# A change to a kernel

A Trainium2 kernel in Tile. Each change is traced through the code before it is run; then its result is given, and at the end why.

## The inputs

From the reference program:

~~~python
D_MODEL = 1024
BATCH = 1
SEQ = 1024
DEPTH = 2
DEC_BATCH = 8
DEC_SEQ = 4
PAST_LEN = 1024
PAGE_SIZE = 128
HEAD_DIM = 64
SB_HEADS = 8
SB_WIDTH = SB_HEADS * HEAD_DIM
SB_BIAS_INIT = -6.0
LRU_WIDTH = D_MODEL // 2
LRU_BLOCKS = 8
LRU_BLOCK_W = LRU_WIDTH // LRU_BLOCKS
CONV_W = 4
RGLRU_C = 8.0
DIL_HEADS = D_MODEL // HEAD_DIM
DIL_WIDTH = DIL_HEADS * HEAD_DIM
DIL_PAIRS = ((128, 1), (512, 4), (2048, 16))
DIL_MAX_WINDOW = 2048
D_FF = 4 * D_MODEL
REL_BUCKETS = 32
REL_MAX_DIST = 2048
Q_BLOCK = 128
NORM_EPS = 1e-6
N_EVEN = (DEPTH + 1) // 2
N_ODD = DEPTH // 2
AB_IN_WIDTH = 3 * SB_WIDTH + 2 * LRU_WIDTH
kernel_name = 'hybrid_sb_rglru_dilated_decode_step'
~~~

The reference program's inputs, by name, type and shape:

~~~text
x_prompt: float32 [1, 1024, 1024]
x_sample: float32 [8, 4, 1024]
cache_sb_k: float32 [1, 80, 128, 8, 64]
cache_sb_v: float32 [1, 80, 128, 8, 64]
state_conv: float32 [1, 8, 3, 512]
state_lru: float32 [1, 8, 512]
cache_dil_k: float32 [1, 8, 1024, 16, 64]
cache_dil_v: float32 [1, 8, 1024, 16, 64]
page_table: int32 [8, 8]
rel_bias: float32 [32, 16]
norm_mix: float32 [2, 1024]
norm_ffn: float32 [2, 1024]
norm_final: float32 [1024]
w_in_ab: float32 [1, 1024, 2560]
sb_bias: float32 [1, 8]
conv_w: float32 [1, 4, 512]
conv_b: float32 [1, 512]
lru_wa: float32 [1, 8, 64, 64]
lru_ba: float32 [1, 512]
lru_wx: float32 [1, 8, 64, 64]
lru_bx: float32 [1, 512]
lru_lambda: float32 [1, 512]
w_out_ab: float32 [1, 1024, 1024]
w_in_c: float32 [1, 1024, 3072]
w_out_c: float32 [1, 1024, 1024]
w_ff1: float32 [2, 1024, 4096]
w_ff2: float32 [2, 4096, 1024]
~~~

## The kernel

This version passes the check below. Parts that the changes do not touch are left out, as marked.

~~~python
from contextlib import ExitStack
from functools import partial
from heapq import heappop, heappush
import numpy as np
import concourse.bass as bass
import concourse.tile as tile
from concourse import mybir
F = mybir.dt.float32
R = mybir.dt.float32r
I32 = mybir.dt.int32
AF = mybir.ActivationFunctionType
OP = mybir.AluOpType
PSUM = bass.MemoryType.PSUM
DRAM = bass.MemoryType.DRAM
D = 1024
SEQ = 1024
NS = 32
NT = SEQ + NS
CW = NT // 3
HD = 64
SBH = 8
DLH = 16
LRU = 512
FF = 4096
EPS = 1e-6
NEG = -1e30
NV = 1160
PKW = 308
DBG = False
SQ2PI2 = 1.5957691216057308
def f32(ap):
    return ap.bitcast(F)
class Later:
    def __init__(self, fn, args):
        self.fn, self.args = fn, args
    def run(self):
        fn, self.fn = self.fn, None
        if fn:
            fn(*self.args)
class Trunk:
# ... lines 41 to 67 left out
    def passed(self, n):
        self.pe += n
        while self.due and self.due[0][0] <= self.pe:
            heappop(self.due)[2].run()
    def mm(self, out, w, x, start, stop):
        self.nc.tensor.matmul(out, w, x, start=start, stop=stop)
        n = int(np.prod(x.shape[1:]))
        self.passed(n if x.dtype == R else 4 * n)
    def tr(self, out, x, ident):
        self.nc.tensor.transpose(out, x, ident)
        self.passed(2 * x.shape[0])
    def after(self, cols, fn, *args):
        t = Later(fn, args)
        self.n += 1
        heappush(self.due, (self.pe + cols, self.n, t))
        return t
    def settle(self):
        while self.due:
            heappop(self.due)[2].run()
    def nm(self, s):
        self.n += 1
        return f"{s}_{self.n}"
    def pool(self, name, bufs=1, space=None, side=None):
        kw = {} if space is None else {"space": space}
        if side is not None:
            kw["side"] = side
        if space is None:
            kw["reuse_waits"] = "tile"
        return self.tc.tile_pool(name=name, bufs=bufs, **kw)
    def ps(self, shape, tag, bufs):
        return self.psum.tile(shape, F, name=self.nm(tag), tag=tag, bufs=bufs)
    def mm_ps(self, shape):
        return self.ps(shape, "mm", self.nmm)
    def qk_ps(self, shape):
        return self.ps(shape, "tr", 4)
    def tr_ps(self, shape):
        return self.ps(shape, "tr", 4)
    def sz_ps(self, shape):
        return self.ps(shape, "sz", 1)
    def pv_ps(self, shape):
        return self.ps(shape, "pv", 1)
    def load_w(self, src, kb, cols):
        s, h, l = (self.wp.tile([128, kb, cols], d, name=self.nm("w"), tag="w", bufs=5) for d in (F, R, R))
        self.nc.sync.dma_start(s, src)
        return s, h, l
    def split_w(self, s, h, l):
        kb = h.shape[1]
        for c in (slice(0, kb // 2), slice(kb // 2, kb)):
            self.nc.scalar.activation(h[:, c], s[:, c], AF.Copy)
        self.nc.gpsimd.tensor_sub(l, s, f32(h))
    def weights(self, src, kb, cols, wait=0):
        w = self.load_w(src, kb, cols)
        self.after(wait, self.split_w, *w) if wait else self.split_w(*w)
        return w[1:]
    def mm3(self, ps, terms):
        n = len(terms)
        for i, (wh, wl, xh, xl) in enumerate(terms):
            mm = self.mm
            mm(ps, wh, xh, start=i == 0, stop=False)
            mm(ps, wh, xl, start=False, stop=False)
            mm(ps, wl, xh, start=False, stop=i == n - 1)
            if i % self.grain == self.grain - 1 and i < n - 1:
                yield 0, 0
    def new_x(self):
        xh = [self.xp.tile([128, NT], R, name=self.nm("xh"), tag="xh", bufs=8) for _ in range(8)]
        xl = [self.xp.tile([128, NT], R, name=self.nm("xl"), tag="xl", bufs=8) for _ in range(8)]
        return xh, xl
    def norm_block(self, k, h, g, st, s):
        nc = self.nc
        if "acc" not in st:
            st["acc"] = self.hp.tile([128, NT], F, name=self.nm("acc"), tag="acc", bufs=1)
# ... lines 139 to 144 left out
        else:
            sq = self.hp.tile([128, NT], F, name=self.nm("sq"), tag="sq", bufs=2)
            nc.scalar.activation(sq[:, s], h[:, s], AF.Square)
            (nc.vector if k == 7 else nc.gpsimd).tensor_add(st["acc"][:, s], st["acc"][:, s], sq[:, s])
    def norm_done(self, h, g, st):
        def done(m, s):
            if m == 7:
                self.norm_block(m, h[m], g, st, s)
            elif s.stop == NT:
                self.norm_block(m, h[m], g, st, slice(0, NT))
        return done
    def norm_finish(self, st):
        acc = st["acc"]
        rstd = st["rstd"] = self.rp.tile([128, NT], F, name=self.nm("rstd"), tag="rstd", bufs=1)
        def sums():
            ps = self.tr_ps([128, 9])
            for t in range(9):
                n = 128 if t < 8 else NS
                self.mm(ps[:n, t:t + 1], acc[:, t * 128:t * 128 + n], self.ones[:, 0:1],
                                 start=True, stop=True)
            r = self.rsqrt(ps)
            st["ready"].append(self.after(self.wnorm[1], self.spread_rstd, r, rstd))
        st["ready"] = [self.after(self.wnorm[0], sums)]
        return rstd
    def spread_rstd(self, r, rstd):
        nc = self.nc
        for c in range(3):
            pb = self.tr_ps([128, 384])
            w = 0
            for t in range(3 * c, 3 * c + 3):
                n = 128 if t < 8 else NS
                self.mm(pb[:, w:w + n], r[:n, t:t + 1].to_broadcast([n, 128]),
                                 self.ident[:n, :n], start=True, stop=True)
                w += n
            nc.scalar.activation(rstd[:, c * 384:c * 384 + w], pb[:, :w], AF.Copy)
    def rsqrt(self, ps, last=True):
        nc = self.nc
        c = ps.shape[1]
        m, r, t = (self.sm.tile([128, 9], F, name=self.nm(n), tag=n, bufs=2)[:, :c] for n in ("ms", "rs", "rt"))
# ... lines 184 to 195 left out
    def run(self):
        tc, nc = self.tc, self.nc
        with ExitStack() as es:
            self.cp = es.enter_context(self.pool("cst"))
            self.sm = es.enter_context(self.pool("small"))
            self.rp = es.enter_context(self.pool("rstd"))
            self.xp = es.enter_context(self.pool("xsp"))
            self.wp = es.enter_context(self.pool("wgt"))
            self.dp = es.enter_context(self.pool("scr", space=DRAM))
            self.psum = es.enter_context(self.pool("psum", space=PSUM))
            self.consts()
            self.hs = [self.dp.tile([8, 128, NT], F, name=f"hs{l}") for l in range(2)]
            self.mix = [self.dp.tile([8, 128, NT], F, name=f"mix{l}") for l in range(2)]
            with self.pool("h0") as hp:
                self.hp = hp
                st = self.load_x(self.hs[0])
                self.consts2()
            st = self.layer0(st, st["rstd"])
            self.layer1(st, st["rstd"])
    def consts(self):
        nc, cp = self.nc, self.cp
        self.ident = cp.tile([128, 128], F, name="ident")
        nc.sync.dma_start(self.ident, self.i["c_id"])
        self.ones = cp.tile([128, 2], F, name="ones")
        nc.vector.memset(self.ones, 1.0)
        self.g = cp.tile([128, 5, 8], F, name="gcol")
        self.vec = cp.tile([128, 4, 40], F, name="vec")
    def consts2(self):
        nc, cp = self.nc, self.cp
        self.pk = cp.tile([128, PKW], F, name="pk")
# ... lines 226 to 234 left out
        self.sbb = cp.tile([128, 2 * SBH], F, name="sbb")
# ... lines 236 to 238 left out
        self.pt = cp.tile([1, 64], I32, name="pt")
        nc.sync.dma_start(self.pt, self.i["page_table"].rearrange("(o b) n -> o (b n)", o=1))
        self.sbr = cp.tile([128, 2], F, name="sbr")
# ... lines 242 to 245 left out
    def load_x(self, hs):
        nc, hp = self.nc, self.hp
        xt = [hp.tile([128, D], F, name=f"xt{t}") for t in range(8)]
        xs = hp.tile([NS, D], F, name="xs")
        gr = hp.tile([8, D], F, name="grow")
        vr = hp.tile([40, LRU], F, name="vrow")
# ... lines 252 to 272 left out
        ss = hp.tile([128, 9], F, name="ss")
        nc.vector.memset(ss, 1.0)
        def square(t, x):
            n = x.shape[0]
            sq = hp.tile([128, D], F, name=self.nm("sq"), tag="sq", bufs=2)
            if t % 2:
                nc.vector.tensor_tensor_reduce(sq[:n], x, x, 1.0, 0.0, OP.mult, OP.add, accum_out=ss[:n, t:t + 1])
            else:
                nc.scalar.activation(sq[:n], x, AF.Square, accum_out=ss[:n, t:t + 1])
# ... lines 282 to 284 left out
        h = [hp.tile([128, NT], F, name=f"h{k}") for k in range(8)]
        def block(k, c, p, n):
            g = self.g[:, 0, k:k + 1]
            hi, lo = st["xh"][k][:, c], st["xl"][k][:, c]
            nc.scalar.activation(hi, p, AF.Copy, scale=g)
            if n % 2:
                nc.scalar.activation(h[k][:, c], p, AF.Copy)
            else:
                nc.vector.tensor_copy(h[k][:, c], p)
            nc.vector.scalar_tensor_tensor(lo, p, g, f32(hi), op0=OP.mult, op1=OP.subtract)
        for half in range(2):
# ... lines 296 to 300 left out
            if half == 0:
# ... lines 302 to 306 left out
                st["rstd"] = self.rp.tile([128, NT], F, name=self.nm("rstd"), tag="rstd", bufs=1)
# ... lines 308 to 317 left out
    def project(self, st, w, evac):
        wh, wl = w
        for c in range(3):
            s = slice(c * CW, (c + 1) * CW)
            ps = self.mm_ps([128, CW])
            yield from self.mm3(ps, [(wh[:, k], wl[:, k], st["xh"][k][:, s], st["xl"][k][:, s]) for k in range(8)])
            for t in st.get("ready", ()):
                t.run()
            evac(ps, s)
            yield 0, 0
    def lru_weights(self, j):
        col = (3 + j % 2) * 512 + j // 2 * 128
        return self.weights(self.i["w_in_ab"][0].rearrange("(k p) f -> p k f", p=128)[:, :, col:col + 128], 8, 128)
    def lru_phase(self, st, rstd):
        nc = self.nc
        V = self.vec
        with self.pool("lru") as lp:
            def T(tag, bufs=2, dtype=F, shape=(128, NT)):
                return lp.tile(list(shape), dtype, name=self.nm(tag), tag=tag, bufs=bufs)
# ... lines 337 to 387 left out
    def lru_conv(self, f, xr, oc, T):
        nc = self.nc
        V = self.vec[:, f]
# ... lines 391 to 406 left out
    def lru_block(self, f, g, xc, bd, sp4, tiny, oc, T):
        nc = self.nc
        V = self.vec[:, f]
# ... lines 410 to 456 left out
        def load(u):
            w = self.load_w(win[:, :, units[u][2]:units[u][2] + 128], 8, 128)
            return w, self.after(14000, self.split_w, *w)
# ... lines 460 to 465 left out
            def ev(ps, s):
                if s.start == 0:
                    pp[nme] = T(nme)
                if nme == "q32":
                    nc.vector.scalar_tensor_tensor(pp[nme][:, s], ps, 1.0 / 8, rstd[:, s], op0=OP.mult, op1=OP.mult)
                else:
                    nc.vector.tensor_mul(pp[nme][:, s], ps, rstd[:, s])
# ... lines 473 to 475 left out
    def split_pair(self, pp, T, rev):
# ... lines 477 to 480 left out
        ka, kb = (T(n, dtype=R, shape=(128, SEQ)) for n in ("ka", "kb"))
        def cut(t, lo, c, back=False):
            w = t[lo:lo + 64, c:c + 512].rearrange("p (a b) -> p a b", b=128)
            return w[:, :, ::-1] if back and rev else w
        def split_q(c, x, qh):
            nc.scalar.activation(cut(qh, x, c), cut(q, x, c, True), AF.Copy)
            nc.vector.tensor_copy(cut(qh, 64 - x, c), f32(cut(qh, x, c)))
            nc.gpsimd.tensor_sub(cut(ql, x, c), cut(q, x, c, True), f32(cut(qh, x, c)))
        def split_k(c, x, kh):
            nc.scalar.activation(cut(kh, x, c), cut(k, x, c), AF.Copy)
            nc.vector.tensor_sub(cut(kh, 64 - x, c), cut(k, x, c), f32(cut(kh, x, c)))
# ... lines 492 to 500 left out
        N = slice(SEQ, NT)
        def split_s(h, l, src):
            nc.scalar.activation(h, src[:, N], AF.Copy)
            nc.vector.tensor_sub(l, src[:, N], f32(h))
# ... lines 505 to 535 left out
    def qk_mm(self, ps, pp, h, i, c0, c1):
        for t in pp["split"]:
            t.run()
        qs = slice(i * 128, (i + 1) * 128)
        q, k = (pp["qa"], pp["ka"]) if h == 0 else (pp["qb"], pp["kb"])
        r = slice(h * 64, h * 64 + 64)
        self.mm(ps[:, :c1 - c0], q[:, qs], k[:, c0:c1], start=True, stop=False)
        self.mm(ps[:, :c1 - c0], pp["ql"][r, qs], k[r, c0:c1], start=False, stop=True)
    def transposed(self, T, g, kp, w, rev):
# ... lines 545 to 553 left out
        hi = T("u", dtype=R, shape=(128, 512)).rearrange("p (a b) -> p a b", a=2)
        lo = T("u", dtype=R, shape=(128, 512)).rearrange("p (a b) -> p a b", a=2)
# ... lines 556 to 568 left out
        def low():
            for a in lows:
                nc.vector.tensor_sub(*a)
        return hi, lo, self.after(600, low)
    def weighted(self, p, pp, T, done, h, g, kp, hi, lo, ready):
        nc = self.nc
        ready.run()
# ... lines 576 to 590 left out
            def out():
                nc.vector.tensor_add(o, pv[0:64, :], o)
                self.after(1000, done, p, slice(h * 64, h * 64 + 64), slice(g * 256, (g + 1) * 256), o)
            self.after(1000, out)
    def s_tile(self, T, i):
        return T("sa", shape=(128, 768), bufs=2) if i // 2 % 2 == 0 else T("sb", shape=(128, 1024), bufs=2)
# ... lines 597 to 607 left out
        def rest():
            nc.gpsimd.tensor_mul(s[:, n - 128:n], s[:, n - 128:n], self.tri)
            nc.vector.tensor_tensor_scan(f[:, :n][:, ::-1], f[:, :n][:, ::-1],
                                         self.ms[:, SEQ - n:][:, ::-1], 1.0, OP.mult, OP.max)
            (nc.gpsimd if i % 2 else nc.vector).tensor_mul(s[:, :n - 1], s[:, :n - 1], f[:, 1:n])
# ... lines 613 to 628 left out
    def manual(self):
        return self.tc.manual_schedule(engines={mybir.EngineType.PE, mybir.EngineType.SP, mybir.EngineType.Pool, })
    def heads(self, pairs, q_step, k_step, v_step, T, rev, done, lag):
        late = []
        def flush(n):
            while len(late) > n:
                late.pop(0)()
                yield 0, 0
        def group(p, pp, h, g, w):
            for kp in range(g + 1):
                for t in w:
                    t[1].run()
                part = self.transposed(T, g, kp, [t[0] for t in w], rev)
                yield 700, 0
                late.append(partial(self.weighted, p, pp, T, done, h, g, kp, *part))
                yield from flush(lag)
# ... lines 645 to 666 left out
    def layer0(self, st, rstd):
# ... lines 668 to 671 left out
        with self.pool("smp0") as sp, self.pool("qkv0") as qkv:
            self.lru_phase(st, rstd)
            def TS(tag, bufs=1, dtype=F, shape=(128, NT)):
                return sp.tile(list(shape), dtype, name=self.nm(tag), tag=tag, bufs=bufs)
            smp = {n: TS(n, dtype=R, shape=(128, 4, NS)) for n in ("qsh", "qsl", "ksh", "ksl")}
            smp.update({n: TS(n, dtype=R, shape=(NS, 512)) for n in ("vsh", "vsl")})
            ats = TS("ats", shape=(128, 4, NS))
            with self.pool("pair0") as pool:
                def T(tag, bufs=1, dtype=F, shape=(128, NT)):
                    if tag == "u":
                        bufs = 18
                    po = qkv if tag in ("q32", "k32", "v32") else pool
                    return po.tile(list(shape), dtype, name=self.nm(tag), tag=tag, bufs=bufs)
                self.ms = T("ms", shape=(128, SEQ))
                self.tri = T("tri", shape=(128, 128))
                nc.gpsimd.memset(self.ms, 0.0)
                nc.sync.dma_start(self.ms[:, SEQ - 128:], self.i["c_mask"])
                nc.vector.tensor_scalar(self.tri, self.ms[:, SEQ - 128:], -1.0, 1.0, op0=OP.mult, op1=OP.add)
# ... lines 690 to 696 left out
                def k_step(p, pp):
                    return self.kv_out(pp, T, p, "k32", ko, kos)
                def v_step(p, pp):
                    return self.kv_out(pp, T, p, "v32", vo, vos)
                def done(p, r, c, o):
                    if p < 3:
                        nc.sync.dma_start(self.mix[0][p][r, c], o)
                    else:
                        if not last:
                            last.append(T("v32"))
                        nc.sync.dma_start(last[0][r, c], o)
                    parts[p] += 1
                def x(tag, dtype=F, shape=(128, NT)):
                    return self.xp.tile(list(shape), dtype, name=self.nm("x"), tag=tag, bufs=8)
                def load(k, wait=0):
# ... lines 712 to 714 left out
                    r = []
                    e = nc.vector if k % 2 else nc.gpsimd
                    for c in (slice(0, 512), slice(512, SEQ)):
                        if k < 3:
                            raw = T("u", shape=(128, 512))
                            nc.sync.dma_start(raw, self.mix[0][k][:, c])
                        else:
                            raw = last[0][:, c]
                        r += [self.after(wait, nc.scalar.activation, a[:, c], raw, AF.Copy),
                              self.after(wait + 2000, e.tensor_sub, b[:, c], raw, f32(a[:, c]))]
                    return r
                def load_lru(k):
                    a, b, raw = (x(t, d) for t, d in (("xh", R), ("xl", R), (("xh", "xl")[k % 2], F)))
                    ops[0][k], ops[1][k] = a, b
                    nc.sync.dma_start(raw, self.mix[0][k])
                    wait = self.wraw
                    return [self.after(wait, nc.scalar.activation, a, raw, AF.Copy),
                            self.after(wait + 3000, (nc.vector if k % 2 else nc.gpsimd).tensor_sub, b, raw, f32(a))]
                att = self.heads(pps, lambda p, pp, h, i: self.sb_scores(pp, T, h, 2 * p + h, i),
                                 k_step, v_step, T, False, done, 2)
                proj = self.projections(st, rstd, win, 512, pps, T)
                with self.manual():
                    self.interleave((proj, 1))
                    for p in range(4):
                        self.split_pair(pps[p], T, False)
                        if p < 3:
                            self.interleave((att, 103.5 if p else 83.5), (proj, 76))
                    sample = self.sb_samples(smp, pps[3], ats, T, x, load, lambda: first.append(
                        self.out_w(self.i["w_out_ab"][0], range(4), 0, 9000)))
                    early = self.early_out(0, self.i["w_out_ab"][0], ops, range(4, 8),
# ... lines 745 to 749 left out
            for k in range(4):
                self.split(ops, k, slice(0, 128), slice(SEQ, NT), ats[:, k])
        with self.pool("hres0", side="right") as self.hr:
            return self.finish_layer(0, ops, self.i["w_out_ab"][0], range(4), first[0])
    def reload_h(self, l):
        h = []
        for k in range(8):
            t = self.hr.tile([128, NT], F, name=self.nm("h"), tag="h", bufs=8)
            self.nc.sync.dma_start(t, self.hs[l][k])
            h.append(t)
        return h
# ... lines 761 to 765 left out
        def load(m):
            w = self.load_w(wout[:, ks[0]:ks[0] + n, m * 128:(m + per) * 128], n, per * 128)
            return w, self.after(14000 * per if m else wait - 6000, self.split_w, *w)
        hm = {}
        def resid(m):
            if m < 8:
                hm[m] = T(tags[m % len(tags)])
                nc.sync.dma_start(hm[m], self.hs[l][m])
        def store(m):
            nc.sync.dma_start(self.hs[l][m], hm[m])
# ... lines 776 to 799 left out
    def split(self, ops, k, r, c, src):
        hi, lo = ops[0][k][r, c], ops[1][k][r, c]
        self.nc.scalar.activation(hi, src, AF.Copy)
        self.nc.vector.tensor_sub(lo, src, f32(hi))
    def add_to(self, h, m):
        def ev(ps, s):
            self.nc.vector.tensor_add(h[m][:, s], ps, h[m][:, s])
        return ev
# ... lines 808 to 821 left out
    def out_w(self, wsrc, ks, m, wait=0):
        n = len(ks)
        wout = wsrc.rearrange("(k p) f -> p k f", p=128)
        return self.weights(wout[:, ks[0]:ks[0] + n, m * 128:m * 128 + 1024 // n], n, 1024 // n, wait)
    def finish_layer(self, l, ops, wsrc, ks, w):
# ... lines 827 to 833 left out
        with self.pool(f"mlp{l}") as hp:
# ... lines 835 to 844 left out
            for g in range(8):
                th = [hp.tile([128, NT], R, name=self.nm("th"), tag="th", bufs=6) for _ in range(4)]
                tl = [hp.tile([128, NT], R, name=self.nm("tl"), tag="tl", bufs=6) for _ in range(4)]
                for f in range(4):
# ... lines 849 to 852 left out
                    def ev(ps, s, f=f):
                        t = hp.tile([128, CW], F, name=self.nm("t"), tag="t", bufs=3)
                        q = hp.tile([128, CW], F, name=self.nm("t2"), tag="t2", bufs=3)
                        nc.vector.scalar_tensor_tensor(t, ps, 0.0, rstd[:, s], op0=OP.max, op1=OP.mult)
                        nc.scalar.activation(q, t, AF.Square)
                        nc.scalar.activation(th[f][:, s], q, AF.Copy)
                        nc.vector.tensor_sub(tl[f][:, s], q, f32(th[f][:, s]))
                    for _ in self.project(st, w, ev):
# ... lines 861 to 866 left out
                    def done(m, s, step=self.norm_done(h, self.g[:, 1], nx)):
                        step(m, s)
                        if s.stop == NT:
                            nc.sync.dma_start(self.hs[1][m], h[m])
# ... lines 871 to 881 left out
    def last_weights(self, w2):
        nc, hp = self.nc, self.hp
        ws = []
        for j in range(4):
            src = w2[:, 28:32, j * 256:(j + 1) * 256]
            if j in (0, 3):
                ws.append(self.weights(src, 4, 256))
                continue
            s, a, b = (hp.tile([128, NT], d, name=self.nm("w"), tag=t, bufs=n)[:, :1024].rearrange(
                "p (k f) -> p k f", k=4) for d, t, n in ((F, ("acc", "sq")[j - 1], j), (R, "th", 6), (R, "tl", 6)))
            nc.sync.dma_start(s, src)
            self.split_w(s, a, b)
            ws.append((a, b))
        return ws
    def last_pass(self, ws, th, tl, h):
        nc = self.nc
        def x(tag):
            return self.xp.tile([128, NT], F, name=self.nm("y"), tag=tag, bufs=8)
# ... lines 900 to 906 left out
        def turned(m, c, s):
            ps = self.tr_ps([128, 3, 128])
            for j in range(3):
                t = 3 * c + j
                n = 128 if t < 8 else NS
                self.tr(ps[:n, j], h[m][:, t * 128:t * 128 + n], self.ident)
            f = slice(m * 128, (m + 1) * 128)
            for j in range(3):
                t = 3 * c + j
                n = 128 if t < 8 else NS
                nc.vector.tensor_mul(y[t][:n, f], ps[:n, j], gb[:n, f])
        def finish(c):
            ps = self.ps([128, 3], "pv", 2)
            ts = range(3 * c, 3 * c + 3)
            for t in ts:
                n = 128 if t < 8 else NS
                self.mm(ps[:n, t - 3 * c:t - 3 * c + 1], acc[:, t * 128:t * 128 + n], self.ones[:, 0:1],
                        start=True, stop=True)
            r = self.rsqrt(ps, c == 2)
            for t in ts:
                n = 128 if t < 8 else NS
                rt = r[:n, t - 3 * c:t - 3 * c + 1]
                for f, e in ((slice(0, 512), 0), (slice(512, D), 1)):
                    if e:
                        nc.scalar.activation(y[t][:n, f], y[t][:n, f], AF.Copy, scale=rt)
                    else:
                        nc.vector.tensor_scalar_mul(y[t][:n, f], y[t][:n, f], rt)
                nc.sync.dma_start(yo[t] if t < 8 else ys, y[t][:n])
        for c in range(3):
            s = slice(c * 384, min(NT, (c + 1) * 384))
            n = s.stop - s.start
            for m in range(8):
                wh, wl = ws[m // 2]
                f = slice(m % 2 * 128, m % 2 * 128 + 128)
                ps = self.mm_ps([128, 384])[:, :n]
# ... lines 942 to 946 left out
                else:
                    nc.scalar.activation(sq[m % 2][:, s], h[m][:, s], AF.Square)
                    (nc.vector if m == 7 else nc.gpsimd).tensor_add(acc[:, s], acc[:, s], sq[m % 2][:, s])
                if m == 7 and c == 2:
                    self.settle()
# ... lines 952 to 955 left out
            if c < 2:
                self.after(3500, finish, c)
    def sb_samples(self, smp, pp, ats, T, x, load, ahead):
        nc = self.nc
        pt = self.pt
        npool = self.i["cache_sb_k"].shape[1]
        def u(dtype=R, shape=(128, 512)):
            return T("u", dtype=dtype, shape=shape)
        pages = [(c, b, kb) for c in ("cache_sb_k", "cache_sb_v") for b in range(8) for kb in range(8)]
        here, rows = [], []
        def fetch():
            if pages:
                cache, b, kb = pages.pop(0)
                t = u(F)
                if kb % 4 == 0:
                    j = b * 8 + kb
                    rows.extend(nc.values_load_multi_w_load_instructions(
                        pt[0:1, j:j + 4], engines=[mybir.EngineType.SP], min_val=0, max_val=npool - 1)[1])
                v = rows.pop(0)
                nc.sync.dma_start(t, self.i[cache][0, bass.ds(v, 1)].rearrange("a r h d -> (a r) (h d)"))
                here.append(t)
# ... lines 977 to 981 left out
        def queries(j):
            e = nc.gpsimd if j else nc.vector
            e.memset(f32(qb[j]), 0.0)
            n = min(3, 8 - 3 * j)
            qbv = qb[j].rearrange("p b (f s) -> p b f s", s=72)
            for h2 in range(2):
                r = slice(h2 * 64, h2 * 64 + 64)
                for c, nme in ((h2 * 4, "qsh"), (32 + h2 * 4, "qsl")):
                    e.tensor_copy(
                        qbv[r, :n, :, c:c + 4],
                        f32(smp[nme][r, :, j * 12:j * 12 + n * 4].rearrange("p f (b t) -> p b f t", t=4)))
        built = [self.after(6000 * j, queries, j) for j in range(3)]
        def ktr():
            t = here.pop(0)
            ps = self.tr_ps([128, 4, 128])
            for fb in range(4):
                self.tr(ps[:, fb, :], t[:, fb * 128:(fb + 1) * 128], self.ident)
            kh, kl = u(), u()
            pf = ps.rearrange("p a b -> p (a b)")
            nc.scalar.activation(kh, pf, AF.Copy)
            return kh, kl, self.after(1300, nc.vector.tensor_sub, kl, pf, f32(kh))
        nv = 0
        def vsplit():
            nonlocal nv
            t = here.pop(0)
            vh, vl = u(), u()
            nc.scalar.activation(vh, t, AF.Copy)
            nv += 1
            e = nc.gpsimd if nv % self.vp == 1 else nc.vector
            return vh, vl, self.after(1300, e.tensor_sub, vl, t, f32(vh))
        zt = [None] * 2
        z, nz = None, 0
        def turn(shape):
            nonlocal nz
            nz += 1
            return self.tr_ps(shape)
        def score(b, kb, kh, kl, ready):
            nonlocal z
            if kb % 4 == 0:
                z = turn([64, 512])
            if b % 4 == 0 and kb == 0:
                zt[b // 4] = x("xh")
# ... lines 1024 to 1026 left out
            for fb in range(4):
                lw = qb[b // 3][:, b % 3, fb * 64:(fb + 1) * 64]
                f = slice(fb * 128, (fb + 1) * 128)
                self.mm(z[:, c:c + 128], lw, kh[:, f], start=fb == 0, stop=False)
                self.mm(z[:, c:c + 128], lw, kl[:, f], start=False, stop=fb == 3)
            if kb % 4 == 3:
                t = u(F, (32, 512))
                nc.scalar.activation(t, z[32:64], AF.Copy)
                rows = slice(b % 4 * 32, b % 4 * 32 + 32)
                nc.vector.tensor_add(zt[b // 4][rows, kb * 128 - 384:kb * 128 + 128], z[0:32], t)
        def weights(half):
            zn = turn([64, 4, NS])
            for b in range(half * 4, half * 4 + 4):
                for fb in range(4):
                    lw = qb[b // 3][:, b % 3, fb * 64:(fb + 1) * 64]
                    self.mm(zn[:, b % 4], lw, smp["ksh"][:, fb], start=fb == 0, stop=False)
                    self.mm(zn[:, b % 4], lw, smp["ksl"][:, fb], start=False, stop=fb == 3)
            t = u(F, (32, 4, NS))
            s, f = zt[half], x("xl")
            nc.scalar.activation(t, zn[32:64], AF.Copy)
            for bl in range(4):
                nc.vector.tensor_add(s[bl * 32:bl * 32 + 32, SEQ:], zn[0:32, bl], t[:, bl])
            nc.scalar.activation(f, s, AF.Sigmoid, bias=self.sbr[:, 1:2], scale=-1.0)
            nc.scalar.activation(s, s, AF.Sigmoid, bias=self.sbr[:, 0:1])
            def rest():
                nc.vector.tensor_mul(s[:, SEQ:], s[:, SEQ:], self.svalid[half])
                nc.vector.tensor_max(f[:, SEQ:], f[:, SEQ:], self.smask[half])
                nc.vector.tensor_tensor_scan(f[:, ::-1], f[:, ::-1], self.zero.to_broadcast([128, NT]), 1.0,
                                             OP.mult, OP.max)
                nc.vector.tensor_mul(s[:, :NT - 1], s[:, :NT - 1], f[:, 1:])
            return self.after(4000, rest)
        def spread(half, ready):
            ready.run()
            ws = [x(t, R, (128, 4, 4, 64)) for t in ("xh", "xl")]
            ws.append(T("wn", dtype=R, shape=(NS, 1, 4, 64), bufs=2))
            lows = []
            for j in range(3):
                m, n = (128, 4) if j < 2 else (NS, 1)
                ps = self.tr_ps([128, 4, 128])
                for kb in range(n):
                    c = (j * 4 + kb) * 128
                    self.tr(ps[:m, kb, :], zt[half][:, c:c + m], self.ident)
                src = ps[:m, :n].rearrange("p k (b r) -> p k b r", b=4)
                hi, lo = (ws[j][..., c:c + 32] for c in (0, 32))
                nc.scalar.activation(hi, src, AF.Copy)
                lows.append(self.after(1300, nc.vector.tensor_sub, lo, src, f32(hi)))
                yield 0, 0
            return ws, lows
        def join(b, o):
            aps = self.tr_ps([128, 4, 4])
            om = u(F, (64, 512))
            nc.vector.tensor_mul(om.rearrange("p (h d) -> p h d", h=8), o.rearrange("p (h d) -> p h d", h=8),
                                 self.xm64[:, :, None].to_broadcast([64, 8, HD]))
            def rest():
                for fb in range(4):
                    self.mm(aps[:, fb], om[:, fb * 128:(fb + 1) * 128], self.sel64, start=True, stop=True)
                nc.vector.tensor_copy(ats[:, :, b * 4:(b + 1) * 4], aps)
            self.after(self.wjoin, rest)
        yield 0, 4000
        late, ready, ws = [], [None] * 2, [None] * 2
        for n in range(64 + self.lag0):
            if n < 64:
# ... lines 1089 to 1096 left out
            if n == 32 + self.lag0 + self.nws:
                ws[0] = yield from spread(0, ready[0])
            yield 0, self.pause0[0]
        while len(pp.get("vlo", ())) < 3:
# ... lines 1101 to 1108 left out
        for b in range(8):
            half = b // 4
            o = turn([64, 512])
            for kb in range(9):
                m = 128 if kb < 8 else NS
# ... lines 1114 to 1119 left out
                else:
                    vh, vl = smp["vsh"], smp["vsl"]
                w, lows = ws[half]
                lows[kb // 4].run()
                lw = w[kb // 4][:m, kb % 4, b % 4]
                self.mm(o, lw, vh, start=kb == 0, stop=False)
                self.mm(o, lw, vl, start=False, stop=kb == 8)
                if kb < 8:
                    yield 0, self.pause0[2]
                if b * 9 + kb == self.nws:
                    ws[1] = yield from spread(1, ready[1])
            join(b, o)
            if b in (2, 3, 5):
# ... lines 1133 to 1136 left out
    def bias_load(self):
        nc, hp = self.nc, self.hp
        oh = hp.tile([33, NV], F, name="oh")
        rb = hp.tile([33, DLH], F, name="rb")
        nc.sync.dma_start(oh, self.i["c_oneh"])
        nc.sync.dma_start(rb[0:32], self.i["rel_bias"])
        nc.vector.memset(rb[32:33], 1.0)
        return oh, rb
    def bias_vec(self, oh, rb):
        nc = self.nc
        self.tv = self.dp.tile([DLH, NV], F, name="tv")
        o = self.hp.tile([DLH, NV], F, name="tvs")
        for c0 in range(0, NV, 512):
            c1 = min(NV, c0 + 512)
            ps = self.qk_ps([DLH, 512])
            self.mm(ps[:, :c1 - c0], rb, oh[:, c0:c1], start=True, stop=True)
            nc.vector.tensor_copy(o[:, c0:c1], ps[:, :c1 - c0])
        nc.sync.dma_start(self.tv, o)
    def layer1(self, st, rstd):
# ... lines 1156 to 1159 left out
        with self.pool("pair1") as pool:
            def T(tag, bufs=1, dtype=F, shape=(128, NT)):
                if tag == "u":
                    bufs = 17
                return pool.tile(list(shape), dtype, name=self.nm(tag), tag=tag, bufs=bufs)
            def small(pp):
                for n in ("qsh", "qsl", "ksh", "ksl"):
                    pp[n] = T(n, dtype=R, shape=(128, NS))
                for n in ("vsh", "vsl"):
                    pp[n] = T(n, dtype=R, shape=(NS, 128))
            pps = [{} for _ in range(8)]
            def k_step(p, pp):
                return self.kv_out(pp, T, p, "k32", ko, kos)
            def v_step(p, pp):
                return self.kv_out(pp, T, p, "v32", vo, vos)
            ops = [[None] * 8 for _ in range(2)]
            def load(k):
                raw = self.xp.tile([128, NT], F, name=self.nm("raw"), tag=("xh", "xl")[k % 2], bufs=8)
                a, b = (self.xp.tile([128, NT], R, name=self.nm("x"), tag=t, bufs=8) for t in ("xh", "xl"))
                for x, t in zip(ops, (a, b)):
                    x[k] = t
                nc.sync.dma_start(raw, self.mix[1][k])
                w = 10000 + 4000 * min(k, 5)
                return (self.after(w, nc.scalar.activation, a, raw, AF.Copy),
                        self.after(w + 3000, (nc.vector if k % 2 else nc.gpsimd).tensor_sub, b, raw, f32(a)))
            def done(p, r, c, o):
                if p < 7:
                    nc.sync.dma_start(self.mix[1][p][r, c], o)
                else:
                    for x in range(2):
                        if ops[x][7] is None:
                            ops[x][7] = self.xp.tile([128, NT], R, name=self.nm("x"), tag=("xh", "xl")[x], bufs=8)
                    self.split(ops, 7, r, c, o)
                if p == 6 and r.start == 64 and c.stop == SEQ:
                    load(6)
# ... lines 1195 to 1199 left out
            with self.manual():
# ... lines 1201 to 1214 left out
                first = self.out_w(self.i["w_out_c"][0], (6, 7), 0)
            self.split(ops, 7, slice(0, 128), slice(SEQ, NT), pps[7]["ats"])
        with self.pool("hres1", side="right") as self.hr:
            self.finish_layer(1, ops, self.i["w_out_c"][0], (6, 7), first)
# ... lines 1219 to 1224 left out
        def power():
            nc.scalar.activation(L[:, :n], L[:, :n], AF.Exp, bias=mx[:, 2:3], accum_out=mx[:, 3:4])
        def scale():
            first.run()
            nc.vector.reciprocal(mx[:, 0:1], mx[:, 3:4])
            nc.vector.tensor_scalar_mul(L[:, :n], L[:, :n], mx[:, 0:1])
# ... lines 1231 to 1248 left out
    def load_bias(self, T, hg):
        if hg < DLH:
            tt = self.tt[hg] = T("tt", shape=(128, SEQ), bufs=2)
            self.nc.sync.dma_start(tt, bass.AP(tensor=self.tv[:].tensor, offset=self.tv[:].offset + hg * NV + 4,
                                               ap=[[1, 128], [1, SEQ]]))
    def dl_samples(self, pairs, T):
# ... lines 1255 to 1258 left out
        for t in (qb, qall):
            nc.gpsimd.memset(f32(t), 0.0)
        qv = qb.rearrange("p (b s) -> p b s", s=132)
        av = qall.rearrange("p (x h b t) -> p x h b t", x=2, h=2, b=8)
        def window(cache, b, cs):
            t = T("u", shape=(128, 4, 128))
            nc.sync.dma_start(t, cache[b, 512:1024, cs].rearrange("(k p) c -> p k c", p=128))
            return t
        def strided(cache, b0, cs):
            t = T("u", shape=(128, 4, 128))
            for j in range(4):
                nc.sync.dma_start(t[:, j],
                                  cache[b0 + j, 0:512, cs].rearrange("(g s) c -> g s c", s=16)[:, 0:4])
            return t
        def loads():
            for p in range(len(pairs)):
                cs = slice(p * 128, (p + 1) * 128)
                for b in range(8):
                    yield window, kc, b, cs
                for b in (0, 4):
                    yield strided, kc, b, cs
                for b in range(8):
                    yield window, vc, b, cs
        todo, here = loads(), []
        def fetch():
            f = next(todo, None)
            if f:
                here.append(f[0](*f[1:]))
        def ktr():
            t = here.pop(0)
            ps = self.tr_ps([128, 4, 128])
            for j in range(4):
                self.tr(ps[:, j, :], t[:, j], self.ident)
            kh, kl = (T("u", dtype=R, shape=(128, 512)) for _ in range(2))
            pf = ps.rearrange("p a b -> p (a b)")
            nc.scalar.activation(kh, pf, AF.Copy)
            return kh, kl, self.after(1300, nc.vector.tensor_sub, kl, pf, f32(kh))
        def vsplit(t):
            v = t.rearrange("p a b -> p (a b)")
            vh, vl = (T("u", dtype=R, shape=(128, 512)) for _ in range(2))
            nc.scalar.activation(vh, v, AF.Copy)
            return vh, vl, self.after(1300, nc.gpsimd.tensor_sub, vl, v, f32(vh))
        nz = 0
        def turn(shape):
            nonlocal nz
            nz += 1
            return self.tr_ps(shape)
        for _ in range(self.ahead1):
            fetch()
        for p, pp in enumerate(pairs):
            cs = slice(p * 128, (p + 1) * 128)
            for t in pp["split_s"]:
                t.run()
            for h2 in range(2):
                r = slice(h2 * 64, h2 * 64 + 64)
                for x, nme in enumerate(("qsh", "qsl")):
                    src = f32(pp[nme][r]).rearrange("p (b t) -> p b t", t=4)
                    c = x * 64 + h2 * 32
                    nc.gpsimd.tensor_copy(qv[r, :, c:c + 4], src)
                    nc.gpsimd.tensor_copy(av[r, x, h2], src)
            tl = T("tl", shape=(128, 1028))
            tb, L = tl[0:64], tl[64:128, 0:672]
            for h2 in range(2):
                nc.sync.dma_start(tb[h2 * 32:(h2 + 1) * 32],
                                  bass.AP(tensor=self.tv[:].tensor, offset=self.tv[:].offset + (2 * p + h2) * NV + 3,
                                          ap=[[0, 8], [-1, 4], [1, 1028]]))
            mx = T("mxs", bufs=1, shape=(128, 4))[64:128]
            z = turn([128, 512])
            late = None
            for b in range(9):
                kt = ktr() if b < 8 else None
                if late:
                    lw = qb[:, (b - 1) * 128:b * 128]
                    late[2].run()
                    self.mm(z, lw, late[0], start=b == 1, stop=False)
                    self.mm(z, lw, late[1], start=False, stop=b == 8)
                    fetch()
                late = kt
                yield 0, self.pause[0]
            tbn = T("tbn", shape=(64, 8, 4))
            nc.vector.tensor_add(tbn, self.bneg.rearrange("p (b t) -> p b t", t=4),
                                 tb[:, None, 1024:1028].to_broadcast([64, 8, 4]))
            t1 = T("u", shape=(64, 512))
            nc.vector.tensor_add(t1, z[0:64], tb[:, 512:1024])
            nc.vector.tensor_tensor_reduce(L[:, 0:512], z[64:128], t1, 1.0, NEG * 2, OP.add, OP.max,
                                           accum_out=mx[:, 0:1])
            z = turn([128, 512])
            late = None
            for b0 in (0, 4, 8):
                kt = ktr() if b0 < 8 else None
                if late:
                    late[2].run()
                    for b in range(b0 - 4, b0):
                        lw = qb[:, b * 128:(b + 1) * 128]
                        j = slice(b % 4 * 128, b % 4 * 128 + 128)
                        self.mm(z[:, :128], lw, late[0][:, j], start=b == 0, stop=False)
                        self.mm(z[:, :128], lw, late[1][:, j], start=False, stop=b == 7)
                    fetch()
                late = kt
                yield 0, self.pause[0]
            self.mm(z[:, 128:160], qall, pp["ksh"], start=True, stop=False)
            self.mm(z[:, 128:160], qall, pp["ksl"], start=False, stop=True)
            t1 = T("u", shape=(64, 512))
            nc.vector.tensor_add(t1[:, :128].rearrange("p (g s) -> p g s", s=4),
                                 z[0:64, :128].rearrange("p (g s) -> p g s", s=4),
                                 tb[:, 0:512].rearrange("p (g s) -> p g s", s=16)[:, :, 0:4])
            nc.vector.tensor_add(t1[:, 128:160], z[0:64, 128:160], tbn.rearrange("p b t -> p (b t)"))
            nc.vector.tensor_tensor_reduce(L[:, 512:672], z[64:128, :160], t1[:, :160], 1.0, NEG * 2, OP.add, OP.max,
                                           accum_out=mx[:, 1:2])
            ready = self.softmax(L, 672, mx, True)
            if p == 0:
                vb = strided(vc, 0, cs)
            nv = [vsplit(here.pop(0)) for _ in range(self.lagw)]
            yield 0, self.pause[1]
            ready.run()
            nb = vsplit(vb)
            ws = T("wst", dtype=R, shape=(128, 6, 8, 16))
            wv = ws.rearrange("p k b (x r) -> p k b x r", x=2)
            ps = self.tr_ps([128, 6, 64])
            for kb in range(6):
                m = 128 if kb < 5 else NS
                self.tr(ps[:m, kb, :], L[:, kb * 128:kb * 128 + m], self.ident[64:, 64:])
            def split_w(wh, wl, src):
                nc.scalar.activation(wh, src, AF.Copy)
                return self.after(1000, nc.vector.tensor_sub, wl, src, f32(wh))
            wready = []
            for sl, m in ((slice(0, 5), 128), (slice(5, 6), NS)):
                for h2 in range(2):
                    src = ps[:m, sl, h2 * 32:(h2 + 1) * 32].rearrange("p k (b t) -> p k b t", b=8)
                    wready.append(split_w(*(wv[:m, sl, :, x, h2 * 4:h2 * 4 + 4] for x in range(2)), src))
            yield 0, self.pause[2]
            for t in wready + pp["vlo"]:
                t.run()
            pp["ats"] = ats = T("ats", bufs=2, shape=(128, NS))
            def join(p, half, o, ats):
                t = T("u", shape=(128, 4, 4))
                for h2 in range(2):
                    r = slice(h2 * 64, h2 * 64 + 64)
                    nc.scalar.activation(t[r], o[r, :, 1, h2], AF.Copy)
                for h2 in range(2):
                    r = slice(h2 * 64, h2 * 64 + 64)
                    nc.vector.tensor_add(ats[r, half * 16:half * 16 + 16].rearrange("p (b t) -> p b t", t=4),
                                         o[r, :, 0, h2], t[r])
                if half and p < 7:
                    self.after(1000, nc.sync.dma_start, self.mix[1][p][:, SEQ:], ats)
            for b in range(8):
                if b % 4 == 0:
                    o = turn([128, 4, 2, 2, 4])
                    nb[2].run()
                    bh, bl, _ = nb
                vh, vl, ready = nv.pop(0)
                ready.run()
                if b + self.lagw < 8:
                    nv.append(vsplit(here.pop(0)))
                for kb in range(6):
                    m = 128 if kb < 5 else NS
                    x = (kb if kb < 4 else b % 4) * 128
                    c = slice(x, x + 128)
                    hi, lo = ((vh[:, c], vl[:, c]), (bh[:, c], bl[:, c]), (pp["vsh"], pp["vsl"]))[max(kb - 3, 0)]
                    ob = o[:, b % 4].rearrange("p x h t -> p (x h t)")
                    self.mm(ob, hi, ws[:m, kb, b], start=kb == 0, stop=False)
                    self.mm(ob, lo, ws[:m, kb, b], start=False, stop=kb == 5)
                fetch()
                if b % 4 == 3:
                    self.after(self.wjoin1, join, p, b // 4, o, ats)
                if b == 1:
                    vb = strided(vc, 4, cs)
                if b == 3:
                    nb = vsplit(vb)
                if b == 6 and p < 7:
                    vb = strided(vc, 0, slice(cs.start + 128, cs.stop + 128))
                yield 0, self.pause[3]
            yield None
def constants():
    c_id = np.eye(128, dtype=np.float32)
    p = np.arange(128)
    c_mask = (p[None, :] >= p[:, None]).astype(np.float32)
    pk = np.zeros((128, PKW), np.float32)
    col = np.arange(32)
    for half in range(2):
        ok = (col[None, :] // 4 == half * 4 + p[:, None] // 32) & (col[None, :] % 4 < p[:, None] % 4)
        pk[:, 64 * half:64 * half + 32] = ~ok
        pk[:, 64 * half + 32:64 * half + 64] = ok
    r = np.arange(64)
    pk[:64, 128:160] = np.where(col[None, :] // 4 == r[:, None] % 32 // 4, 0.0, NEG)
    pk[:64, 160:164] = r[:, None] % 4 == np.arange(4)[None, :]
    pk[:16, 164:168] = r[:16, None] % 4 == np.arange(4)[None, :]
    pk[:16, 172:300] = p[None, :] // 64 == (r[:16, None] % 8) // 4
    pk[:64, 300:308] = np.arange(8)[None, :] == (r[:, None] % 32) // 4
    dist = 1027 - np.arange(NV)
    df = np.maximum(dist.astype(np.float32), np.float32(1.0))
    large = 16 + (np.log(df / np.float32(16)) / np.float32(np.log(128.0)) * np.float32(16)).astype(np.int32)
    bucket = np.where(dist < 16, dist, np.minimum(large, 31))
    count = (dist <= 128).astype(int) + ((dist % 4 == 0) & (dist <= 512)) + ((dist % 16 == 0) & (dist <= 2048))
    oh = np.zeros((33, NV), np.float32)
    for y in range(NV):
        if dist[y] >= 0 and count[y] > 0:
            oh[bucket[y], y] = 1.0
            oh[32, y] = np.log(np.float32(count[y]))
        else:
            oh[32, y] = NEG
    return {"c_id": c_id, "c_mask": c_mask, "c_pack": pk, "c_oneh": oh}
_INS = ["x_prompt", "x_sample", "cache_sb_k", "cache_sb_v", "state_conv", "state_lru", "cache_dil_k", "cache_dil_v",
        "page_table", "rel_bias", "norm_mix", "norm_ffn", "norm_final", "w_in_ab", "sb_bias", "conv_w", "conv_b",
        "lru_wa", "lru_ba", "lru_wx", "lru_bx", "lru_lambda", "w_out_ab", "w_in_c", "w_out_c", "w_ff1", "w_ff2"]
_OUTS = [(1, 1024, 1024), (8, 4, 1024), (1, 1, 1024, 8, 64), (1, 1, 1024, 8, 64), (1, 8, 4, 8, 64), (1, 8, 4, 8, 64),
         (1, 1, 3, 512), (1, 8, 3, 512), (1, 1, 512), (1, 8, 512), (1, 1, 1024, 16, 64), (1, 1, 1024, 16, 64),
         (1, 8, 4, 16, 64), (1, 8, 4, 16, 64)]
def kernel(**inputs):
    import concourse.bacc as bacc
    from concourse.bass_utils import run_bass_kernel_spmd
    nc = bacc.Bacc("TRN2", target_bir_lowering=False, num_devices=1)
    arrays = {f"in_{n}_dram": np.ascontiguousarray(inputs[n]) for n in _INS}
    arrays.update(constants())
    ins = {}
    for n, a in arrays.items():
        key = n[3:-5] if n.startswith("in_") else n
        ins[key] = nc.dram_tensor(n, a.shape, mybir.dt.from_np(a.dtype), kind="ExternalInput").ap()
    outs = [nc.dram_tensor(f"out_{j}_dram", s, F, kind="ExternalOutput").ap() for j, s in enumerate(_OUTS)]
# ... lines 1478 to 1482 left out
~~~

## The check

Each version is built for the chip and then run in the instruction-level simulator with its race detector on. The run must end, and the outputs must be finite and agree with the reference within bounds. A version can fail by a data race, a semaphore race, a deadlock, NaN or inf, wrong values, a read of memory that it has not written, or a refusal by the build. The simulator fills memory that was never written with NaN and refuses most reads of bytes that still belong to an earlier tile. Tile gives a tile its slot at its first write; tiles of one tag take their slots in the order in which the code first writes them, while other ready work may be reordered; a deadlock over slots is found when the kernel is built.

## Change 1, to the kernel above

~~~diff
--- before.py
+++ after.py
@@ -1372,8 +1372,9 @@
             yield 0, self.pause[1]
             ready.run()
             nb = vsplit(vb)
-            ws = T("wst", dtype=R, shape=(128, 6, 8, 16))
-            wv = ws.rearrange("p k b (x r) -> p k b x r", x=2)
+            ws = T("wst", dtype=R, shape=(128, 6, 144))
+            nc.gpsimd.memset(f32(ws[:, :, 128:]), 0.0)
+            wv = ws[:, :, :128].rearrange("p k (b x r) -> p k b x r", b=8, x=2)
             ps = self.tr_ps([128, 6, 64])
             for kb in range(6):
                 m = 128 if kb < 5 else NS
@@ -1391,19 +1392,17 @@
                 t.run()
             pp["ats"] = ats = T("ats", bufs=2, shape=(128, NS))
             def join(p, half, o, ats):
-                t = T("u", shape=(128, 4, 4))
-                for h2 in range(2):
-                    r = slice(h2 * 64, h2 * 64 + 64)
-                    nc.scalar.activation(t[r], o[r, :, 1, h2], AF.Copy)
-                for h2 in range(2):
-                    r = slice(h2 * 64, h2 * 64 + 64)
-                    nc.vector.tensor_add(ats[r, half * 16:half * 16 + 16].rearrange("p (b t) -> p b t", t=4),
-                                         o[r, :, 0, h2], t[r])
+                v = T("u", shape=(32, 4, 4, 32))
+                nc.vector.transpose(v.rearrange("p b q r -> p (b q r)"), o.rearrange("p b f -> p (b f)"))
+                for q in range(4):
+                    c = q // 2 * 4
+                    nc.vector.tensor_add(ats[q * 32:q * 32 + 32, half * 16:half * 16 + 16]
+                                         .rearrange("p (b t) -> p b t", t=4), v[:, :, q, c:c + 4], v[:, :, q, c + 8:c + 12])
                 if half and p < 7:
                     self.after(1000, nc.sync.dma_start, self.mix[1][p][:, SEQ:], ats)
             for b in range(8):
                 if b % 4 == 0:
-                    o = turn([128, 4, 2, 2, 4])
+                    o = turn([32, 4, 128])
                     nb[2].run()
                     bh, bl, _ = nb
                 vh, vl, ready = nv.pop(0)
@@ -1415,9 +1414,9 @@
                     x = (kb if kb < 4 else b % 4) * 128
                     c = slice(x, x + 128)
                     hi, lo = ((vh[:, c], vl[:, c]), (bh[:, c], bl[:, c]), (pp["vsh"], pp["vsl"]))[max(kb - 3, 0)]
-                    ob = o[:, b % 4].rearrange("p x h t -> p (x h t)")
-                    self.mm(ob, hi, ws[:m, kb, b], start=kb == 0, stop=False)
-                    self.mm(ob, lo, ws[:m, kb, b], start=False, stop=kb == 5)
+                    lw = ws[:m, kb, b * 16:b * 16 + 32]
+                    self.mm(o[:, b % 4], lw, hi, start=kb == 0, stop=False)
+                    self.mm(o[:, b % 4], lw, lo, start=False, stop=kb == 5)
                 fetch()
                 if b % 4 == 3:
                     self.after(self.wjoin1, join, p, b // 4, o, ats)
~~~

### Trace

1. The diff, hunk by hunk.
 - `ws` (tag "wst", one slot by the default of `T`) becomes [128, 6, 144]. A Pool `memset` writes columns 128..143, and `wv` becomes a view of columns 0..127.
 - `join` now takes one "u" tile `v` of (32, 4, 4, 32), does one VectorE transpose from PSUM `o` into it, then four adds into `ats`. Two ScalarE copies and two VectorE adds disappear.
 - `o` becomes [32, 4, 128] on tag "tr" (4 slots).
 - In the PV loop the operands swap: weights are stationary (32 columns) and V is moving (128 columns).

2. Does the new `wv` address the same elements? The old row had 8*16 = 128 elements, split as b, (x r) with x=2, r=8. The new one splits columns 0..127 as (b x r) with b=8, x=2, so r=8. Element (b, x, r) sits at b*16 + x*8 + r in both. Only the k stride changes, 128 to 144, and each k row stays inside its tile.

3. Is every byte of the stationary operand written? `lw = ws[:m, kb, b*16:b*16 + 32]`.
 - b=0 reads columns 0..31, the weights of batches 0 and 1. b=3 reads 48..79. b=7 reads 112..143, with 128..143 being the memset pad.
 - Columns 0..127 come from `split_w`: slices 0:5 with 128 rows and 5:6 with 32 rows, both h2 halves, x=0 by `activation` and x=1 by the deferred subtract.
 - `for t in wready + pp["vlo"]: t.run()` emits every deferred subtract before the first PV matmul, so batch b+1's columns are written before batch b reads them.
 - kb=5 reads rows 0..31 only, which are written. The memset covers all 128 rows of the pad. No unwritten byte is read.

4. Is the memset legal and ordered? It writes SBUF through `f32(...)`, as `nc.gpsimd.memset(f32(t), 0.0)` does for `qb`, which is later read as R. No PSUM operand is involved. It is now the first write of `ws`, so it takes the slot and waits for the previous pair's matmuls. Pool order is manual, so could this close a cycle? The previous pair's PV matmuls precede it in code, and each one's inputs were forced before it by `ready.run()`, `nb[2].run()` and the `wready` loop. As far as these inputs go, PE therefore needs no Pool instruction behind this memset in order to release the slot.

5. Matmul shapes. `o[:, b % 4]` is [32, 128], `lw` is [m, 32] and `hi` is [m, 128]; the product `lw.T @ hi` is [32, 128].
 - b=0, kb=0: m=128, `vh[:, 0:128]`. kb=4: `bh[:, c]` with c from b%4. kb=5: m=32 with `pp["vsh"]`, allocated as (NS, 128).
 - Both operands are R. The output starts at partition 0, and 32 rows are one quadrant. The moving width of 128 is under 512.
 - Row f = x*8 + h2*4 + t for f<16; rows 16..31 hold products with the next batch's weights, or zero at b=7. All are finite.

6. PSUM extent and flags. 4*128*4 = 2048 bytes is one bank. Each b issues 12 matmuls with start at kb=0 and no yield inside the kb loop. The Trainium skill's PSUM page says a first matmul clears bits, not data, over the bank and the quadrants written. When b=1 starts, b=0's group is complete, so its 128 columns keep their data. The four groups never overlap in time within the tile, and `turn` opens a new one at b=4. No partial sum is lost.

7. Does the transpose give what the adds assume? Input is [32, 512], output [32, 512]. The VectorE page describes independent 32×32 blocks. Block index is b*4 + q, so `v[dd, b, q, f]` = `o[f, b, q*32 + dd]`. One PSUM input and an fp32 SBUF output break no stated rule; the skill gives no dtype limit for this instruction. All 32 rows and 512 columns of `o` were written before `join` at b%4 == 3. What the builder accepts for the call's shapes is not visible beyond this.

8. The adds.
 - q=0: c=0, V dims 0..31 of head 0, columns 0..3 (weight high) plus 8..11 (weight low). q=1: same c, dims 32..63.
 - q=2 and 3: c=4, columns 4..7 plus 12..15, head 1.
 - Output rows q*32..q*32+31 are dims in h2*64 order, the layout the old code made from `r`. Shapes are [32, 4, 4] on all three operands.
 - The high and low V terms are already summed in PSUM, so nothing is omitted.
 - Both inputs start at partition 0, one quadrant, so the two-SBUF-input hang rule has no case here. The output may start elsewhere: `zt[b // 4][rows, ...]` is already added from `z[0:32]` and `t`.

9. What waits left with the removed copies? ScalarE no longer reads `o`; VectorE alone reads it, then reads `v`. Tile orders transpose after the matmuls, adds after the transpose, and release of `o` after the transpose. The `ats` DMA remains 1000 columns later in code. No cross-engine read lacks a tracked tile.

10. Slots and deferred work. `v` takes one "u" slot as `t` did, 2048 bytes like other "u" tiles, and its readers follow in the same function. `mm` counts `x.shape[1:]`, now 128 instead of 16, so a batch passes 1536 columns instead of 192. Deferred items that are pending while a batch runs, such as the `vsplit` subtracts, therefore fire earlier in code. Could the store of `ats` for p=6 fall behind `load(6)`? `layer1`'s interleaving and `interleave` itself are left out; no printed line shows such an inversion.

11. Space: `ws` grows by 6*16*4 = 384 bytes per partition. The pair1 total cannot be formed from printed lines; the growth is small.

12. No fault is established. The riskiest access is the 32-column stationary read at b=7; `nc.gpsimd.memset(f32(ws[:, :, 128:]), 0.0)` closes it. The remaining risks are builder handling of the transpose, the 384 bytes and the shifted column clock. The forecast is that the version passes.

Verdict before the run: it passes the check (chance of passing: 75 in 100).

### Result

The version passed the check.

## Why change 1 passed

A near version read memory that it had not written, or went out of bounds:

~~~text
RuntimeError: Attempt to read data for sbuf tensor wst_3094_16284 (id: 1711) accessed memory that's potentially conflicting with
  - h_1975_8525 (line 757, 
~~~

From that version to this one:

~~~diff
--- before.py
+++ after.py
@@ -1373,7 +1373,7 @@
             ready.run()
             nb = vsplit(vb)
-            wf = T("wst", dtype=R, shape=(128, 49 * 16))
-            nc.gpsimd.memset(f32(wf[:, 48 * 16:]), 0.0)
-            wv = wf[:, :48 * 16].rearrange("p (k b x r) -> p k b x r", k=6, b=8, x=2)
+            ws = T("wst", dtype=R, shape=(128, 6, 144))
+            nc.gpsimd.memset(f32(ws[:, :, 128:]), 0.0)
+            wv = ws[:, :, :128].rearrange("p k (b x r) -> p k b x r", b=8, x=2)
             ps = self.tr_ps([128, 6, 64])
             for kb in range(6):
@@ -1415,5 +1415,5 @@
                     c = slice(x, x + 128)
                     hi, lo = ((vh[:, c], vl[:, c]), (bh[:, c], bl[:, c]), (pp["vsh"], pp["vsl"]))[max(kb - 3, 0)]
-                    lw = wf[:m, (kb * 8 + b) * 16:(kb * 8 + b) * 16 + 32]
+                    lw = ws[:m, kb, b * 16:b * 16 + 32]
                     self.mm(o[:, b % 4], lw, hi, start=kb == 0, stop=False)
                     self.mm(o[:, b % 4], lw, lo, start=False, stop=kb == 5)
~~~

The place most easily broken is the 32-column stationary read at batch 7, which runs 16 columns past that batch's weights. The rule comes from the message and the check: most reads of bytes not written by this tile, and still belonging to an earlier one, are refused in the simulator.

In the near version `lw = wf[:m, (kb * 8 + b) * 16:(kb * 8 + b) * 16 + 32]` let each block's overhang fall into the next block. At kb=4, b=7 it reads columns 624..655 with m=128, and 640..655 are block kb=5, b=0. That block is written through `(slice(5, 6), NS)`, so only rows 0..31 exist; rows 32..127 were never written. Its memset covered columns 768..783 alone. The message names the `wst` tile against an earlier `h` tile, which fits these rows; the exact instruction is likely this one, since the message is cut off.

Here each kb has 144 columns, and kb=4, b=7 reads 112..143 of its own row. `nc.gpsimd.memset(f32(ws[:, :, 128:]), 0.0)` writes columns 128..143 on all 128 partitions for all six kb. At kb=5, `m` is 32 and those rows are written.

The near version's extra columns feed only rows 16..31 of `o`, while the adds read transposed columns 0..15. Wrong values on a chip would not follow; not run.

The trace in hindsight. The forecast was right. Step 3 decided it: "b=7 reads 112..143, with 128..143 being the memset pad" together with "The memset covers all 128 rows of the pad" and the 32-row limit at kb=5. It did not single out kb=4, b=7, where a 128-row read would meet the 32-row block without a pad per kb, but its reasons cover that case. Step 10 rested on left-out `interleave` and `layer1`, and step 7 on how the builder accepts the transpose; the pass settles both for the build and simulator only, along with the 384-byte growth and the shifted column clock.

To carry over. When a matmul's stationary slice is widened past its own block, check for the last block of each outer index which rows of the overhang are written, especially where the next block holds fewer rows.
